# A change to a kernel

A Trainium2 kernel in Tile. Each change is traced through the code before it is run; then its result is given, and at the end why.

## The inputs

From the reference program:

~~~python
D_MODEL = 1024
BATCH = 1
SEQ = 1024
DEPTH = 1
MIX_WIDTH = D_MODEL
RWKV_WIDTH = MIX_WIDTH // 2
RWKV_HEAD = 64
RWKV_HEADS = RWKV_WIDTH // RWKV_HEAD
DECAY_LORA = 64
ICLR_LORA = 64
VMIX_LORA = 32
MLA_WIDTH = MIX_WIDTH - RWKV_WIDTH
MLA_V_HEAD = 64
MLA_HEADS = MLA_WIDTH // MLA_V_HEAD
MLA_NOPE = 64
MLA_ROPE = 32
Q_LORA = 384
KV_LORA = 256
ROPE_THETA = 10000.0
Q_BLOCK = 128
NORM_EPS = 1e-6
GN_EPS = 64e-5
SHIFT_WIDTH = 3 * RWKV_WIDTH + DECAY_LORA + ICLR_LORA
O_GR = SHIFT_WIDTH
O_CQ = O_GR + RWKV_WIDTH
O_CKV = O_CQ + Q_LORA
O_KR = O_CKV + KV_LORA
O_GM = O_KR + MLA_ROPE
IN_WIDTH = O_GM + MLA_WIDTH
kernel_name = 'hymba_rwkv7_mla_adaln_block'
_first_inputs = setup_inputs
~~~

The reference program's inputs, by name, type and shape:

~~~text
x: float32 [1, 1024, 1024]
c: float32 [1, 1024]
positions: int32 [1, 1024]
norm_g: float32 [1, 1024]
w_ada: float32 [1, 1024, 3072]
b_ada: float32 [1, 3072]
w_in: float32 [1, 1024, 3360]
w_vmix_down: float32 [0, 1024, 32]
mu_shift: float32 [1, 1664]
mu_vmix: float32 [0, 32]
w0: float32 [1, 512]
w_decay_up: float32 [1, 64, 512]
a0: float32 [1, 512]
w_iclr_up: float32 [1, 64, 512]
v0: float32 [0, 512]
w_vmix_up: float32 [0, 32, 512]
k_k: float32 [1, 512]
k_a: float32 [1, 512]
r_k: float32 [1, 8, 64]
lnx_w: float32 [1, 512]
lnx_b: float32 [1, 512]
q_norm_g: float32 [1, 384]
kv_norm_g: float32 [1, 256]
w_uq: float32 [1, 384, 768]
w_ukv: float32 [1, 256, 1024]
w_out: float32 [1, 1024, 1024]
final_g: float32 [1024]
~~~

## The kernel

This version passes the check below. Parts that the changes do not touch are left out, as marked.

~~~python
import math
from contextlib import ExitStack, contextmanager
import numpy as np
import concourse.bass as bass
import concourse.tile as tile
from concourse import mybir
from concourse._compat import with_exitstack
F32 = mybir.dt.float32
F32R = mybir.dt.float32r
BF16 = mybir.dt.bfloat16
I32 = mybir.dt.int32
AF = mybir.ActivationFunctionType
ALU = mybir.AluOpType
AX = mybir.AxisListType
PSUM = bass.MemoryType.PSUM
DRAM = bass.MemoryType.DRAM
P = 128
S = 1024
D = 1024
NK = D // P
HALF = 512
H = 8
NP = 4
RW = 512
C = 64
NC_ = S // C
O_LORA = 1536
O_GR = 1664
O_CQ = 2176
O_CKV = 2560
O_KR = 2816
O_GM = 2848
EPS = 1e-6
GN_EPS = 64e-5
KAPPA = math.exp(-0.5)
PRIO = 3000
QUICK = 30
BKR = 6
BV = 4
CB = {"GA": 10, "rq": 3, "KB": 2, "ST": 2, "N": 1}
AHEAD = 3
WRAW = 2
PREP = (0, 1, 2, 3, 4, 5, 7)
PROD = (8, 9, 13, 14)
TURN = (2, 3, 4, 5)
TMAT = (11, 13)
STEPS = (16, 16, 24, 24, 24, 24, 24, 24, 24, 24, 9)
RATE = (2.3, 2.3, 2, 2, 2, 2, 2, 2, 1.7, 0.7, 1)
SCALE = 96 ** -0.5
_COLS = [("c", 8), ("norm_g", 8), ("b_shift", 8), ("b_scale", 8), ("mu", 13), ("a0", 4), ("k_k", 4),
         ("k_a", 4), ("r_k", 4), ("lnx_w", 8), ("lnx_b", 8), ("q_g", 3), ("kv_g", 2),
         ("inv", 1), ("sgn", 1), ("hs_a", 1), ("hs_b", 1), ("ones", 1), ("pw", 1)]
_COL = {}
for _n, _k in _COLS:
    _COL[_n] = sum(k for _, k in _COLS[: len(_COL)])
NCOL = sum(k for _, k in _COLS)
_CST = [("ident", 128), ("blk", 128), ("cum", 128), ("m_a", 128), ("m_b", 128), ("caus", 128)]
_CS = {}
for _n, _k in _CST:
    _CS[_n] = (sum(k for _, k in _CST[: len(_CS)]), _k)
NCST = sum(k for _, k in _CST)
@with_exitstack
def hymba_kernel(ctx: ExitStack, tc: tile.TileContext, x, pos, cols, cst, winit, w_ada, b_gate, w_in, w_lora, w0,
                 w_uqn, w_uqr, w_k, w_v, w_out, final_g, out, dbg=None):
    nc = tc.nc
    V, A, G, T, SY = nc.vector, nc.scalar, nc.gpsimd, nc.tensor, nc.sync
    def tap(name, ap):
        if dbg is not None and name in dbg:
            SY.dma_start(dbg[name], ap)
    def pool(stack, name, bufs=1, **kw):
        if kw.get("space") is not DRAM:
            kw["reuse_waits"] = "tile"
        return stack.enter_context(tc.tile_pool(name=name, bufs=bufs, **kw))
    const = pool(ctx, "const")
    dram = pool(ctx, "dram", space=DRAM)
    colt = const.tile([P, NCOL], F32, name="colt")
    SY.dma_start(colt[:], cols)
    cstt = const.tile([P, NCST], F32, name="cstt")
    SY.dma_start(cstt[:], cst)
    def col(name, i=0):
        return colt[:, _COL[name] + i: _COL[name] + i + 1]
    def cs(name):
        a, n = _CS[name]
        return cstt[:, a: a + n]
    ident = cs("ident")
    identb = const.tile([P, P], BF16, name="identb")
    V.tensor_copy(identb[:], ident)
    causb = const.tile([P, P], BF16, name="causb")
    V.tensor_copy(causb[:], cs("caus"))
    rs = [const.tile([P, 8], F32, name=f"rs{i}") for i in range(2)]
    d_cos = dram.tile([P, S], F32, name="d_cos")
    d_sin = dram.tile([P, S], F32, name="d_sin")
    d_gate = dram.tile([1, D], F32, name="d_gate")
    d_bv = [dram.tile([P, S], F32, name=f"d_bv{p}") for p in range(NP)]
    d_y = [dram.tile([P, S], F32, name=f"d_y{p}") for p in range(NP)]
    d_gr = [dram.tile([P, S], F32, name=f"d_gr{p}") for p in range(NP)]
    d_gm = [dram.tile([P, S], F32, name=f"d_gm{p}") for p in range(NP)]
    d_c = [dram.tile([P, S], F32, name=f"d_c{p}") for p in range(5)]
    d_kr = dram.tile([2, 32, S], F32, name="d_kr")
    d_n = [dram.tile([32, 32, 32], F32, name=f"d_n{i}") for i in range(8)]
    d_w = [dram.tile([32, 32, 32], F32, name=f"d_w{i}") for i in range(8)]
    d_qr = dram.tile([2, H, 32, S], F32, name="d_qr")
    held = ExitStack()
    ch = pool(held, "ch", side="right")
    right = ExitStack()
    hpool = pool(right, "hT", side="right")
    wpool = pool(right, "wst", side="right")
    hTh = [hpool.tile([P, S], F32R, name=f"hTh{k}") for k in range(NK)]
    hTl = [hpool.tile([P, S], F32R, name=f"hTl{k}") for k in range(NK)]
    w_in_r = w_in.rearrange("(k p) n -> p k n", p=P)
    def load_w(c0, m, dst=wpool, nb=4):
        parts = []
        for q in range(2):
            ks = slice(q * 4, q * 4 + 4)
            raw = wpool.tile([P, 4, P], F32, tag="wraw", name="wraw", bufs=WRAW)
            hi = dst.tile([P, 4, P], F32R, tag="whi", name="whi", bufs=nb - 1)
            lo = dst.tile([P, 4, P], F32R, tag="wlo", name="wlo", bufs=nb - 1)
            SY.dma_start(raw[:, :, :m], w_in_r[:, ks, c0:c0 + m])
            A.copy(hi[:, :, :m], raw[:, :, :m])
            G.tensor_tensor(lo[:, :, :m], raw[:, :, :m], hi[:, :, :m].bitcast(F32), ALU.subtract)
            parts.append((hi, lo))
        return parts
    def mm3(ps, m, w, hsl, k, first, last):
        hi, lo = w[k // 4]
        a, b = hTh[k][:, hsl], hTl[k][:, hsl]
        T.matmul(ps[:m], lhsT=hi[:, k % 4, :m], rhs=a, start=first, stop=False)
        T.matmul(ps[:m], lhsT=hi[:, k % 4, :m], rhs=b, start=False, stop=False)
        T.matmul(ps[:m], lhsT=lo[:, k % 4, :m], rhs=a, start=False, stop=last)
    evp = pool(ctx, "evp")
    banks = ExitStack()
    psM = pool(banks, "psM", 2, space=PSUM)
    banks_a = ExitStack()
    psA = pool(banks_a, "psA", 2, space=PSUM)
    left = ExitStack()
    lwp = pool(left, "lwp")
    LW = lwp.tile([P, S], F32, name="LW")
    hpi = lwp.tile([P, 1], F32, name="hpi")
    V.memset(hpi[:], math.pi / 2)
    a0h = lwp.tile([P, 4], F32, name="a0h")
    V.tensor_scalar(a0h[:], colt[:, _COL["a0"]:_COL["a0"] + 4], 0.5, None, ALU.mult)
    kah = lwp.tile([P, 4], F32, name="kah")
    V.tensor_scalar(kah[:], colt[:, _COL["k_a"]:_COL["k_a"] + 4], 0.5, None, ALU.mult)
    kam = lwp.tile([P, 4], F32, name="kam")
    V.tensor_scalar(kam[:], kah[:], -1.0, 1.0, ALU.mult, ALU.add)
    omu = lwp.tile([P, 13], F32, name="omu")
# ... lines 146 to 148 left out
    def etile(nm):
        return evp.tile([P, HALF], F32, tag="e2", name=nm, bufs=3)
    def evac_shift(ti, dest):
        carry = []
        def f(h, ps):
            if dest is None:
                o = etile("pst")
            else:
                o = rkvp.tile([P, HALF], F32, tag="v" if dest[1] == "v" else "kr", name=f"rkv_{dest}_{h}",
                              bufs=BV if dest[1] == "v" else BKR)
                rkv[dest + (h,)] = o
            A.activation(o[:], ps[:], AF.Copy, scale=omu[:, ti:ti + 1])
            V.scalar_tensor_tensor(o[:, 1:], ps[:, 0:HALF - 1], col("mu", ti), o[:, 1:], ALU.mult, ALU.add)
            if h == 0:
                cy = evp.tile([P, 1], F32, tag="cy", name="cy", bufs=4)
                V.tensor_scalar(cy[:], ps[:, HALF - 1:HALF], col("mu", ti), None, ALU.mult)
                carry.append(cy)
            else:
                V.tensor_tensor(o[:, 0:1], o[:, 0:1], carry[0][:], ALU.add)
            if dest is None:
                hs = slice(h * HALF, (h + 1) * HALF)
                A.activation(LW[0:64, hs], o[0:64], AF.Tanh)
                A.copy(LW[64:128, hs], o[64:128])
        return f
    def evac_gate(dst):
        def f(h, ps):
            tg = etile("tg")
            A.activation(tg[:], ps[:], AF.Tanh, scale=0.5)
            V.scalar_tensor_tensor(tg[:], tg[:], 1.0, ps[:], ALU.add, ALU.mult)
            SY.dma_start(dst[:, h * HALF:(h + 1) * HALF], tg[:])
        return f
    cc = colt[:, _COL["c"]:_COL["c"] + 8]
    csil = const.tile([P, 8], F32, name="csil")
    A.activation(csil[:], cc, AF.Tanh, scale=0.5)
    V.scalar_tensor_tensor(csil[:], csil[:], 1.0, cc, ALU.add, ALU.mult)
    V.tensor_scalar(csil[:], csil[:], 0.5, None, ALU.mult)
    w_ada_r = w_ada.rearrange("(e p) n -> p e n", p=P)
    GROUP = [(O_LORA, evac_shift(12, None)), (RW, evac_shift(4, (0, "k"))), (0, evac_shift(0, (0, "r")))]
    with ExitStack() as s0:
        st = pool(s0, "st0")
        xt = [ch.tile([P, D], F32, tag=t, name=f"xt{i}", bufs=CB[t])
              for i, t in enumerate(("rq", "rq", "rq", "KB", "KB", "ST", "ST", "N"))]
        bs1 = st.tile([P, 8], F32, name="bs1")
        V.tensor_scalar(bs1[:], colt[:, _COL["b_scale"]:_COL["b_scale"] + 8], 1.0, None, ALU.add)
        def load_ada(kt):
            parts = []
            for q in range(4):
                t = ch.tile([P, 2, 2, P], F32, tag="GA", name="wa", bufs=CB["GA"])
                for g in range(2):
                    SY.dma_start(t[:, :, g, :], w_ada_r[:, 2 * q:2 * q + 2, g * D + kt * P:g * D + (kt + 1) * P])
                parts += [t[:, 0], t[:, 1]]
            return parts
        for i in range(8):
            SY.dma_start(xt[i][:], x[i * P:(i + 1) * P, :])
        wa = [load_ada(0)]
        ws = [load_w(c0, P, *a) for (c0, _), a in zip(GROUP, ((), (), (st, 3)))]
        for i in range(8):
            junk = st.tile([P, D], F32, tag="junk", name="junk")
            ss = st.tile([P, 1], F32, tag="ss", name="ss", bufs=8)
            A.activation(junk[:], xt[i][:], AF.Square, accum_out=ss[:])
            V.tensor_scalar(ss[:], ss[:], 1.0 / D, EPS, ALU.mult, ALU.add)
            G.tensor_tensor(ss[:], ss[:], col("pw"), ALU.pow)
            V.tensor_scalar(xt[i][:], xt[i][:], ss[:], None, ALU.mult)
        acc = [[(psM if m == 0 else psA).tile([P, HALF], F32, tag=t, name=f"acc{m}{h}", bufs=1 if m == 1 else 2)
                for h, t in enumerate(tags)] for m, tags in enumerate((("mm", "mm"), ("rc", "ry"), ("rt", "rt")))]
        for kt in range(NK):
            w = wa[kt]
            if kt + 1 < NK:
                wa.append(load_ada(kt + 1))
            ma = st.tile([P, 2, P], F32, tag="ma", name="ma", bufs=2)
            V.tensor_scalar(ma[:], w[0], csil[:, 0:1], None, ALU.mult)
            for e in range(1, 8):
                V.scalar_tensor_tensor(ma[:], w[e], csil[:, e:e + 1], ma[:], ALU.mult, ALU.add)
            mp = psA.tile([P, 2], F32, tag="rp", name="mp")
            T.matmul(mp[:, 0:1], lhsT=ma[:, 0, :], rhs=col("ones"), start=True, stop=True)
            T.matmul(mp[:, 1:2], lhsT=ma[:, 1, :], rhs=col("ones"), start=True, stop=True)
            sc = st.tile([P, 2], F32, tag="sc", name="sc", bufs=2)
            V.tensor_scalar(sc[:, 0:1], mp[:, 0:1], col("b_shift", kt), None, ALU.add)
            V.tensor_scalar(sc[:, 1:2], mp[:, 1:2], bs1[:, kt:kt + 1], col("norm_g", kt), ALU.add, ALU.mult)
            for h in range(2):
                hs = slice(h * HALF, (h + 1) * HALF)
                tp = psA.tile([P, HALF], F32, tag="rp", name="tp")
                for j in range(4):
                    T.transpose(tp[:, j * P:(j + 1) * P], xt[h * 4 + j][:, kt * P:(kt + 1) * P], ident)
                hf = st.tile([P, HALF], F32, tag="hf", name="hf", bufs=2)
                A.activation(hf[:], tp[:], AF.Identity, scale=sc[:, 1:2], bias=sc[:, 0:1])
                A.copy(hTh[kt][:, hs], hf[:])
                V.tensor_tensor(hTl[kt][:, hs], hf[:], hTh[kt][:, hs].bitcast(F32), ALU.subtract)
                for m in range(3):
                    mm3(acc[m][h], P, ws[m], hs, kt, kt == 0, kt == NK - 1)
        for m in range(3):
            for h in range(2):
                GROUP[m][1](h, acc[m][h])
    for k in range(NK):
        tap(f"hT{k}", hTh[k][:].bitcast(F32))
    tap("LW", LW[:])
    def proj(c0, m, evac):
        def steps(w):
            for h in range(2):
                ps = psM.tile([P, HALF], F32, tag="mm", name="mm")
                for k in range(NK):
                    mm3(ps, m, w, slice(h * HALF, (h + 1) * HALF), k, k == 0, k == NK - 1)
                    if k == NK - 1:
                        evac(h, ps)
                    yield
        return lambda: load_w(c0, m), steps
    def shift_tile(p, nm):
        ti = {"r": 0, "k": 4, "v": 8}[nm] + p
        return proj(ti * P, P, evac_shift(ti, (p, nm)))
    def latent(which, c0, n, base):
        def ev(i):
            def f(h, ps):
                cr = etile("craw")
                A.copy(cr[:], ps[:])
                SY.dma_start(d_c[base + i][:, h * HALF:(h + 1) * HALF], cr[:])
                sq = etile("csq")
                A.activation(sq[:], ps[:], AF.Square)
                sp = psM.tile([P, 4], F32, tag="mm", name="lps")
                for j in range(4):
                    T.matmul(sp[:, j:j + 1], lhsT=sq[:, j * P:(j + 1) * P], rhs=col("ones"), start=True, stop=True)
                r = rs[which][:, h * 4:h * 4 + 4]
                if i == 0:
                    V.tensor_copy(r, sp[:])
                else:
                    V.tensor_tensor(r, r, sp[:], ALU.add)
                if i == n - 1:
                    V.tensor_scalar(r, r, 1.0 / (n * P), EPS, ALU.mult, ALU.add)
                    G.tensor_tensor(r, r, col("pw").to_broadcast([P, 4]), ALU.pow)
            return f
        return [proj(c0 + i * P, P, ev(i)) for i in range(n)]
    def tables():
        lim = 3.1415925
        for h in range(2):
            hs = slice(h * HALF, (h + 1) * HALF)
            pi_ = etile("pi_")
            SY.dma_start(pi_[:].bitcast(I32), pos[:, hs].to_broadcast([P, HALF]))
            ang = etile("ang")
            V.tensor_copy(ang[:], pi_[:].bitcast(I32))
            V.tensor_scalar(ang[:], ang[:], col("inv"), None, ALU.mult)
            nn = etile("nn")
            V.tensor_scalar(nn[:], ang[:], 1.0 / (2 * math.pi), 12582912.0, ALU.mult, ALU.add)
            V.tensor_scalar(nn[:], nn[:], 12582912.0, None, ALU.subtract)
            for part in (6.25, 0.033203125, 2 * math.pi - 6.25 - 0.033203125):
                V.scalar_tensor_tensor(ang[:], nn[:], -part, ang[:], ALU.mult, ALU.add)
            V.tensor_scalar(ang[:], ang[:], lim, -lim, ALU.min, ALU.max)
            V.scalar_tensor_tensor(nn[:], ang[:], -1.0, ang[:], ALU.mult, ALU.max)
            A.activation(nn[:], nn[:], AF.Sin, scale=-1.0, bias=hpi[:])
            A.activation(ang[:], ang[:], AF.Sin, scale=col("sgn"))
            SY.dma_start(d_cos[:, hs], nn[:])
            SY.dma_start(d_sin[:, hs], ang[:])
    def rotate(x, n, hs, dst, tile=None, tabs=None):
        swap = [(i + 16) % 32 for i in range(32)]
        tile = tile or (lambda nm, dt=F32: evp.tile([P, HALF], dt, tag="e2", name=nm, bufs=3))
        x = x[0:n]
        y = tile("rot")[0:n]
        V.stream_shuffle(y, x, swap)
        for i, (t, d) in enumerate(((x, d_cos), (y, d_sin))):
            if tabs is None:
                tab = tile("tab")[0:n]
                SY.dma_start(tab, d[0:n, hs])
            else:
                tab = tabs[i][:, hs]
            V.tensor_tensor(t, t, tab, ALU.mult)
        V.tensor_tensor(x, x, y, ALU.add)
        hi = tile("rh", F32R)[0:n]
        lo = tile("rl", F32R)[0:n]
        A.copy(hi, x)
        V.tensor_tensor(lo, x, hi.bitcast(F32), ALU.subtract)
        SY.dma_start(dst[0], hi.bitcast(F32))
        SY.dma_start(dst[1], lo.bitcast(F32))
    def krope():
        def ev(h, ps):
            hs = slice(h * HALF, (h + 1) * HALF)
            kr = etile("kraw")
            A.copy(kr[0:32], ps[0:32])
            rotate(kr, 32, hs, [d_kr[j, :, hs] for j in range(2)])
        return proj(O_KR, 32, ev)
    tm = pool(left, "tm")
    TTs = [ch.tile([P, 8, C], F32, name=f"TT{i}") for i in range(2)]
# ... lines 328 to 330 left out
    def t2(nm, shape=(P, 8, C)):
        return tm.tile(list(shape), F32, tag="t2", name=nm, bufs=5)
    def flat(t):
        return t[:].rearrange("p c t -> p (c t)")
    def prep(un):
        p, h = un["p"], un["h"]
        hs = slice(h * HALF, (h + 1) * HALF)
        cp = slice(p * P, (p + 1) * P)
        r, k = (rkv.pop((p, n, h)) for n in "rk")
        wl = tm.tile([P, P], F32, tag="wl", name="wl", bufs=2)
        SY.dma_start(wl[:], w_lora[:, cp])
        w0b = tm.tile([P, P], F32, tag="w0b", name="w0b", bufs=2)
# ... lines 343 to 346 left out
        ps = psA.tile([P, 4, P], F32, tag="rp", name="zps")
# ... lines 348 to 354 left out
        ps = psA.tile([P, HALF], F32, tag="rp", name="nps")
# ... lines 356 to 358 left out
        rn = tm.tile([P, 8], F32, tag="rn", name="rn", bufs=2)
# ... lines 360 to 362 left out
        ps = psA.tile([P, HALF], F32, tag="rp", name="aps")
# ... lines 364 to 371 left out
        ps = psA.tile([P, 8, C], F32, tag="rp", name="cps")
        for i in range(4):
            T.matmul(flat(ps)[:, i * P:(i + 1) * P], lhsT=z[:, i, :], rhs=cs("cum"), start=True, stop=True)
        E = tm.tile([P, 8, C + 1], F32, tag="E", name="E")
# ... lines 376 to 379 left out
        eL = ch.tile([P, 8], F32, tag="eL", name="eL", bufs=4)
        G.tensor_copy(eL[:], E[:, :, C])
        yield
        ps = psA.tile([P, HALF], F32, tag="rp", name="kps")
# ... lines 384 to 387 left out
        kb = tm.tile([P, 8, 2, C], F32, tag="kb", name="kb", bufs=2)
        rq = ch.tile([P, 8, 2, C], F32, tag="rq", name="rq", bufs=CB["rq"])
# ... lines 390 to 400 left out
        ps = psA.tile([P, HALF], F32, tag="rp", name="bps")
# ... lines 402 to 408 left out
    def products(un, q, s):
        p, h, kb, rq = un["p"], un["h"], un["kb"], un["rq"]
        ps = psA.tile([P, 4, P], F32, tag="rp", name="gps")
# ... lines 412 to 417 left out
        ga = ch.tile([P, 4, P], F32, tag="GA", name="GA", bufs=CB["GA"])
# ... lines 419 to 424 left out
    def alloc_b(un):
        un["KB"] = ch.tile([P, 2, 8, C], F32, tag="KB", name="KB", bufs=CB["KB"])
        un["ST"] = ch.tile([P, 8, 2, C], F32, tag="ST", name="ST", bufs=CB["ST"])
    def turn_kb(un, s):
        ps = psA.tile([P, 8, C], F32, tag="rt", name="tps")
        rows = slice(s * 64, s * 64 + 64)
        for c in range(8):
            T.transpose(ps[:, c, :], un["kb"][rows, c, :, :].rearrange("p a t -> p (a t)"), ident[rows, rows])
        A.activation(un["KB"][:, s], ps[:], AF.Copy, scale=col("hs_b" if s else "hs_a"))
    def turn_v(un, q):
        qs = slice(q * 4, q * 4 + 4)
        ps = psA.tile([64, 4, P], F32, tag="rt", name="vps")
        for i in range(4):
            c = q * 4 + i
            T.transpose(ps[:, i, :], un["v"][:, c * C:(c + 1) * C], ident)
        A.copy(un["ST"][64:128, qs, 0, :], ps[:, :, 0:64])
        A.copy(un["ST"][0:64, qs, 1, :], ps[:, :, 64:128])
    def invert(un):
        i = 2 * un["p"] + un["h"]
        N = ch.tile([P, 32, 32], F32, tag="N", name="N", bufs=CB["N"])
        for q in range(4):
            SY.dma_start(N[q * 32:(q + 1) * 32], d_n[i][:])
        W = ch.tile([P, 8, 32], F32, tag="W", name="W")
        SY.dma_start(W[:].rearrange("p i t -> p (i t)"), winit)
        tp = ch.tile([P, 128], F32, tag="wtmp", name="wtmp")
# ... lines 450 to 458 left out
    def fetch(un):
        i = 2 * un["p"] + un["h"]
        TT = un["TT"] = TTs[un["h"]]
        dw = d_w[i][:].rearrange("(s c b) i j -> s b i c j", s=2, b=2)
        W1 = ch.tile([P, 8, 32], F32, tag="W1", name="W1")
        T1 = un["T1"] = ch.tile([P, 8, 32], F32, tag="T1", name="T1")
        for s in range(2):
            a = s * 64
            SY.dma_start(W1[a:a + 32], dw[s, 0])
            SY.dma_start(TT[a + 32:a + 64, :, 32:64], dw[s, 1])
            SY.dma_start(TT[a:a + 32, :, 0:32], dw[s, 0])
            V.transpose(flat(T1)[a:a + 32], flat(W1)[a:a + 32])
    def tmat(un):
        GA, TT, T1 = un["GA"], un["TT"], un["T1"]
        ps = psA.tile([P, 8, 32], F32, tag="rt", name="y1ps")
# ... lines 474 to 478 left out
        Y1 = ch.tile([P, 8, 32], F32, tag="Y1", name="Y1")
# ... lines 480 to 482 left out
        ps = psA.tile([P, 8, 32], F32, tag="rt", name="y2ps")
# ... lines 484 to 495 left out
    def quick():
        with tc.high_priority(offset=QUICK):
            yield
    def chain(un, nxt):
# ... lines 500 to 506 left out
        rcs = psA.tile([P, 2, 3, C], F32, tag="rc", name="rc", bufs=1)
        Y = un["Y"] = psA.tile([P, 8, C], F32, tag="ry", name="Y", bufs=1)
        for c in range(8):
# ... lines 510 to 513 left out
            UV = ch.tile([P, 2, C], F32, tag="UV", name="UV", bufs=3)
            X = ch.tile([P, C], F32, tag="X", name="X", bufs=2)
            last = c == 7 and nxt is None
            with quick():
# ... lines 518 to 520 left out
                if not last:
                    Sd = ch.tile([P, C], F32, tag="Sd", name="Sd", bufs=2)
# ... lines 523 to 545 left out
    def post(un):
        p, h, Y = un["p"], un["h"], un["Y"]
        hs = slice(h * HALF, (h + 1) * HALF)
        ys = evp.tile([P, 8, C], F32, tag="p2", name="ys", bufs=2)
        A.copy(ys[:], Y[:])
        s1 = evp.tile([P, 8], F32, tag="s1", name="s1")
# ... lines 552 to 555 left out
        y2 = evp.tile([P, 8, C], F32, tag="p2", name="y2", bufs=2)
        A.activation(y2[:], ys[:], AF.Square)
        s2 = evp.tile([P, 8], F32, tag="s2", name="s2")
# ... lines 559 to 562 left out
        for _ in range(3):
            yield
        for q in range(2):
            last = p == NP - 1 and h == 1
            ps = (psM if last else psA).tile([64, 4, P], F32, tag="mm" if last else "rt", name="ytps")
# ... lines 568 to 574 left out
        bv = evp.tile([P, HALF], F32, tag="p2", name="bv", bufs=2)
# ... lines 576 to 578 left out
        gr = evp.tile([P, HALF], F32, tag="p2", name="gr", bufs=2)
# ... lines 580 to 583 left out
    def gate_r(p):
        return proj(O_GR + p * P, P, evac_gate(d_gr[p]))
    def gate_m(p):
        return proj(O_GM + p * P, P, evac_gate(d_gm[p]))
    st2 = ExitStack()
    lat = {}
    def split_to(hi, lo, src, hi_eng="act", lo_eng="dve"):
        if hi_eng == "act":
            A.copy(hi, src)
        else:
            G.tensor_scalar(hi, src, 1.0, 1.0, ALU.mult, ALU.mult)
        (V if lo_eng == "dve" else G).tensor_tensor(lo, src, hi.bitcast(F32), ALU.subtract)
    def load_c(which, n, base, nm):
        chi = [cpool.tile([P, S], F32R, name=f"{nm}h{i}") for i in range(n)]
        clo = [cpool.tile([P, S], F32R, name=f"{nm}l{i}") for i in range(n)]
        for h in range(2):
            hs = slice(h * HALF, (h + 1) * HALF)
            if which:
                ps = psM.tile([P, HALF], F32, tag="mm", name="rps")
# ... lines 603 to 614 left out
    def load_up(w, g, n, c0, m, tag, raws, his, bufs=1):
        hi = his.tile([P, n, m], F32R, tag=tag + "h", name=tag + "h", bufs=bufs)
        lo = his.tile([P, n, m], F32R, tag=tag + "l", name=tag + "l", bufs=bufs)
        for k in range(n):
            raw = raws(tag + "r")[:, :m]
            SY.dma_start(raw, w[k * P:(k + 1) * P, c0:c0 + m])
            G.tensor_scalar(raw, raw, col(g, k), 1.0, ALU.mult, ALU.mult)
            split_to(hi[:, k], lo[:, k], raw)
        return hi, lo
    def up(ps, n, w, c0, m, ct, hs):
        hi, lo = w
        chi, clo = ct
        for k in range(n):
            T.matmul(ps, lhsT=hi[:, k, c0:c0 + m], rhs=chi[k][:, hs], start=k == 0, stop=False)
            T.matmul(ps, lhsT=hi[:, k, c0:c0 + m], rhs=clo[k][:, hs], start=False, stop=False)
            T.matmul(ps, lhsT=lo[:, k, c0:c0 + m], rhs=chi[k][:, hs], start=False, stop=k == n - 1)
            if k < n - 1:
                yield
    def load_qk(hp, raws=etile):
        return (load_up(w_k, "kv_g", 2, hp * P, P, "wk", raws, b1), load_up(w_uqn, "q_g", 3, hp * P, P, "wq", raws, b1))
    def heads_qk(hp, w):
        wk, wq = w
        for n, w, ct, dst in ((2, wk, lat["ckv"], KT), (3, wq, lat["cq"], QT)):
            for h in range(2):
                hs = slice(h * HALF, (h + 1) * HALF)
                ps = psM.tile([P, HALF], F32, tag="mm", name="qkps")
# ... lines 641 to 649 left out
    KT, QT = [], []
    def qk_tiles(pool, b):
        KT.append(pool.tile([96, 2, 2, S], F32R, name=f"kt{b}"))
        QT.append(pool.tile([96, 2, 2, S], F32R, name=f"qt{b}"))
        for s in range(2):
            G.dma_start(KT[b][64:96, s], d_kr[:].rearrange("j r t -> r j t"))
    def latents():
        nonlocal cpool, b1
        left.close()
        cpool = pool(st2, "cT")
        b1 = pool(st2, "b1")
        lat["cq"] = load_c(0, 3, 0, "cq")
        yield
        lat["ckv"] = load_c(1, 2, 3, "ckv")
        yield
        lat["wr"] = [load_up(w_uqr, "q_g", 3, 0, P, "wq", etile, b1)]
        yield
    def values():
        nonlocal Vt
        right.close()
        Vt = pool(st2, "vt").tile([P, 8, NP, 2, 2, C], F32R, name="Vt")
        ckv = lat["ckv"]
        with ExitStack() as s2:
            b2 = pool(s2, "b2v")
            def raws(nm):
                return b2.tile([P, HALF], F32, tag="raw", name=nm, bufs=4)
            def qrope(i, h):
                hs = slice(h * HALF, (h + 1) * HALF)
                ps = psM.tile([P, HALF], F32, tag="mm", name="qrps")
                yield from up(ps[:], 3, lat["wr"][i], 0, P, lat["cq"], hs)
                q1 = b2.tile([P, HALF], F32, tag="q1", name="q1", bufs=2)
                A.copy(q1[:], ps[:])
                rotate(q1, P, hs, [d_qr[j, 4 * i:4 * i + 4, :, hs].rearrange("h r t -> (h r) t") for j in range(2)],
                       lambda nm, dt=F32: b2.tile([P, HALF], dt, tag=nm, name=nm, bufs=2), tabs)
                yield
# ... lines 685 to 687 left out
            for d in (d_cos, d_sin):
                tabs.append(b2.tile([P, S], F32, name="tabs", tag="tabs", bufs=2))
                SY.dma_start(tabs[-1][:], d[:])
            yield from qrope(0, 0)
            for i in range(8):
                ps = psM.tile([P, HALF], F32, tag="mm", name="vps")
# ... lines 694 to 714 left out
    def gate_row():
        for q in range(4):
            qs = slice(q * 256, (q + 1) * 256)
            ag = wpool.tile([P, 256], F32, tag="ag", name="ag")
            for e in range(8):
                wg = wpool.tile([P, 256], F32, tag="wg", name="wg", bufs=2)
# ... lines 721 to 723 left out
                if e == 0:
                    V.tensor_scalar(ag[:], wg[:], csil[:, 0:1], None, ALU.mult)
                else:
                    V.scalar_tensor_tensor(ag[:], wg[:], csil[:, e:e + 1], ag[:], ALU.mult, ALU.add)
            gs = wpool.tile([1, 256], F32, tag="gs", name="gs")
            SY.dma_start(gs[:], b_gate[:, qs])
            gp = psM.tile([1, 256], F32, tag="mm", name="gp")
            T.matmul(gp[:], lhsT=col("ones"), rhs=ag[:], start=True, stop=True)
            V.tensor_tensor(gs[:], gp[:], gs[:], ALU.add)
            V.tensor_scalar(gs[:], gs[:], 0.5, None, ALU.mult)
            SY.dma_start(d_gate[:, qs], gs[:])
        yield
    tiles = [shift_tile(0, "v"), shift_tile(1, "k"), shift_tile(1, "r"), shift_tile(1, "v")]
# ... lines 737 to 739 left out
    def filler():
        ws = [tiles[0][0]()]
        gr = gate_row()
        for i, (_, steps) in enumerate(tiles):
            if i + 1 < len(tiles):
                ws.append(tiles[i + 1][0]())
            if i == 9:
                tables()
            if i >= 4:
                next(gr, None)
            if i == len(tiles) - 1:
                while not turned:
                    yield
                la = latents()
                for j, _ in enumerate(steps(ws[i])):
                    if j % 3 == 0:
                        next(la, None)
                    yield
            else:
                yield from steps(ws[i])
        yield from values()
    def after(n):
        at_ = {}
        def put(j, f):
            at_.setdefault(j, []).append(f)
        if n < 8:
            g = prep(units[n])
            for j in PREP:
                put(j, lambda g=g: next(g, None))
            for j, (q, s) in zip(PROD, ((0, 0), (0, 1), (1, 0), (1, 1))):
                put(j, lambda q=q, s=s: products(units[n], q, s))
            put(PROD[3], lambda: invert(units[n]))
        if 1 <= n < 9:
            un = units[n - 1]
            put(0, lambda: alloc_b(un))
            put(1, lambda: fetch(un))
            for j, (f, a) in zip(TURN, ((turn_kb, 0), (turn_kb, 1), (turn_v, 0), (turn_v, 1))):
                put(j, lambda f=f, a=a: f(un, a))
            g2 = tmat(un)
# ... lines 779 to 788 left out
    for n in range(11):
        at_ = after(n)
        rec = chain(units[n - 2], units[n - 1] if n % 2 == 0 else None) if 2 <= n < 10 else None
        for j in range(STEPS[n]):
            if rec is not None:
                next(rec, None)
            for f in at_.pop(j, ()):
                f()
            if n == 8 and j == TURN[3]:
                turned.append(1)
            debt += RATE[n]
            while debt >= 1:
                next(fill, None)
                debt -= 1
        assert not at_, at_.keys()
    for _ in fill:
        pass
    held.close()
    banks_a.close()
    for p in range(NP):
        tap(f"y{p}", d_y[p][:])
        tap(f"gm{p}", d_gm[p][:])
    for p in range(5):
        tap(f"c{p}", d_c[p][:])
    tap("cos", d_cos[:])
    tap("sin", d_sin[:])
    yp_pool = pool(ctx, "yp", side="right")
    yg = [yp_pool.tile([P, S], F32, name=f"yg{p}") for p in range(NP)]
    st3 = ExitStack()
    qk_tiles(pool(st3, "qk1", side="right"), 1)
    at = pool(st3, "at", 2, side="right")
    psB = pool(banks, "psB", space=PSUM)
    rss = b1.tile([P, 8], F32, name="rss")
    V.tensor_scalar(rss[:], rs[0][:], SCALE, None, ALU.mult)
    rsn = b1.tile([P, 8], F32, name="rsn")
    V.tensor_scalar(rsn[:], rs[0][:], -SCALE, None, ALU.mult)
    PTs = {}
    def scores(hp, s, i):
        qh, ql = (QT[hp % 2][:, s, j] for j in range(2))
        kh, kl = (KT[hp % 2][:, s, j] for j in range(2))
        n = (i + 1) * P
        qs = slice(i * P, (i + 1) * P)
        sp = psB.tile([P, S], F32, tag="s", name="sp", bufs=2)
        for a in range(0, n, HALF):
            e = min(n, a + HALF)
            lastp = e == n
            T.matmul(sp[:, a:e], lhsT=qh[:, qs], rhs=kh[:, a:e], start=True, stop=False)
            T.matmul(sp[:, a:e], lhsT=qh[:, qs], rhs=kl[:, a:e], start=False, stop=False)
            T.matmul(sp[:, a:e], lhsT=ql[:, qs], rhs=kh[:, a:e], start=False, stop=not lastp)
            if lastp:
                T.matmul(sp[:, n - P:n], lhsT=identb[:], rhs=causb[:], start=False, stop=True)
        mx = at.tile([P, 1], F32, tag="mx", name="mx", bufs=4)
        V.reduce_max(mx[:], sp[:, 0:n], axis=AX.X)
        V.tensor_scalar(mx[:], mx[:], rsn[:, i:i + 1], None, ALU.mult)
        pr = at.tile([P, S], F32, tag="pr", name="pr", bufs=3)
        sm = at.tile([P, 1], F32, tag="sm", name="sm", bufs=4)
        A.activation(pr[:, 0:n], sp[:, 0:n], AF.Exp, scale=rss[:, i:i + 1], bias=mx[:], accum_out=sm[:])
        V.reciprocal(sm[:], sm[:])
        G.tensor_scalar(pr[:, 0:n], pr[:, 0:n], sm[:], 1.0, ALU.mult, ALU.mult)
        return pr
    def turn(hp, s, i, pr):
        g, b = i // 2, i % 2
        if b == 0:
            PTs[hp, s, g] = [[at.tile([P, 4, 256], F32R, tag=f"PT{w}", name=f"PT{w}", bufs=3) for w in "hl"]
                             for _ in range(0, i + 2, 4)]
        bs = slice(b * P, (b + 1) * P)
        for j0 in range(0, i + 1, 4):
            m = min(4, i + 1 - j0)
            th, tl = PTs[hp, s, g][j0 // 4]
            tp = psB.tile([P, 4, P], F32, tag="tp", name="tp", bufs=2)
            for j in range(m):
                T.transpose(tp[:, j, :], pr[:, (j0 + j) * P:(j0 + j + 1) * P], ident)
            A.copy(th[:, 0:m, bs], tp[:, 0:m])
            V.tensor_tensor(tl[:, 0:m, bs], tp[:, 0:m], th[:, 0:m, bs].bitcast(F32), ALU.subtract)
    def mix(hp, s, g):
        nj = 2 * g + 2
        yp = yg[hp]
        PT = PTs.pop((hp, s, g))
        op = psM.tile([P, 256], F32, tag="mm", name="op")
        for j in range(nj):
            a = P if j == nj - 1 else 0
            th, tl = PT[j // 4]
            lw = Vt[:, j, hp, s, :, :].rearrange("p a d -> p (a d)")
            T.matmul(op[:, a:256], lhsT=lw, rhs=th[:, j % 4, a:256], start=j == 0, stop=False)
            T.matmul(op[:, a:256], lhsT=lw, rhs=tl[:, j % 4, a:256], start=False, stop=j == nj - 1)
        gs = slice(g * 256, (g + 1) * 256)
        main = slice(s * 64, s * 64 + 64)
        rest = slice(64 - s * 64, 128 - s * 64)
        oc = evp.tile([P, 256], F32, tag="p2", name="oc", bufs=2)
        A.copy(oc[main], op[rest])
        V.tensor_tensor(oc[main], op[main], oc[main], ALU.add)
        G.tensor_tensor(yp[main, gs], oc[main], yp[main, gs], ALU.mult)
    def attend(hp):
        SY.dma_start(yg[hp][:], d_gm[hp][:])
        for s in range(2):
            for i in range(8):
                queue.append((hp, s, i, scores(hp, s, i)))
                if len(queue) > AHEAD:
                    drain()
    def drain():
        hp, s, i, pr = queue.pop(0)
        turn(hp, s, i, pr)
        if i % 2:
            mix(hp, s, i // 2)
    queue = []
    for hp in range(NP):
        if hp + 1 < NP:
            for _ in heads_qk(hp + 1, load_qk(hp + 1)):
                pass
        with tc.high_priority(offset=PRIO):
            attend(hp)
    with tc.high_priority(offset=PRIO):
        while queue:
            drain()
    st3.close()
    st2.close()
    banks.close()
    for p in range(NP):
        tap(f"yg{p}", yg[p][:])
    o1 = pool(ctx, "o1")
    psC = pool(ctx, "psC", 8, space=PSUM)
    gb = o1.tile([P, D], F32, name="gb")
    SY.dma_start(gb[:], d_gate[:].to_broadcast([P, D]))
    fg = o1.tile([P, D], F32, name="fg")
    SY.dma_start(fg[:], final_g.to_broadcast([P, D]))
    yh = [o1.tile([P, S], F32R, name=f"yh{k}") for k in range(8)]
    yl = [o1.tile([P, S], F32R, name=f"yl{k}") for k in range(8)]
    wo = {}
    for n in range(2):
        for k in range(8):
            if n == 0:
                if k < 4:
                    yr = o1.tile([P, S], F32, tag="yr", name="yr", bufs=2)
                    SY.dma_start(yr[:], d_y[k][:])
                else:
                    yr = yg[k - 4]
                for h in range(2):
                    hs = slice(h * HALF, (h + 1) * HALF)
                    split_to(yh[k][:, hs], yl[k][:, hs], yr[:, hs])
            raw = o1.tile([P, HALF], F32, tag="wor", name="wor", bufs=2)
            SY.dma_start(raw[:], w_out[k * P:(k + 1) * P, n * HALF:(n + 1) * HALF])
            G.tensor_tensor(raw[:], raw[:], gb[:, n * HALF:(n + 1) * HALF], ALU.mult)
            hi = o1.tile([P, HALF], F32R, tag="woh", name="woh", bufs=10)
            lo = o1.tile([P, HALF], F32R, tag="wol", name="wol", bufs=10)
            split_to(hi[:], lo[:], raw[:])
            wo[n, k] = (hi, lo)
    def omm(ps, n, k, i, first, last):
        ts_ = slice(i * P, (i + 1) * P)
        hi, lo = wo[n, k]
        T.matmul(ps, lhsT=yh[k][:, ts_], rhs=hi[:], start=first, stop=False)
        T.matmul(ps, lhsT=yh[k][:, ts_], rhs=lo[:], start=False, stop=False)
        T.matmul(ps, lhsT=yl[k][:, ts_], rhs=hi[:], start=False, stop=last)
    pso = [psC.tile([P, HALF], F32, tag="po", name="po") for _ in range(8)]
# ... lines 942 to 945 left out
    for i in range(8):
        xr = o1.tile([P, D], F32, tag="xr", name="xr", bufs=8)
        SY.dma_start(xr[:], x[i * P:(i + 1) * P, :])
        xo.append(xr)
        V.tensor_tensor(xr[:, 0:HALF], xr[:, 0:HALF], pso[i][:], ALU.add)
    for i in range(8):
        ps = psC.tile([P, HALF], F32, tag="po", name="po")
# ... lines 953 to 956 left out
        jk = o1.tile([P, D], F32, tag="jk", name="jk", bufs=1)
        ss = o1.tile([P, 1], F32, tag="oss", name="oss", bufs=2)
        A.activation(jk[:], xr[:], AF.Square, accum_out=ss[:])
        V.tensor_scalar(ss[:], ss[:], 1.0 / D, EPS, ALU.mult, ALU.add)
        G.tensor_tensor(ss[:], ss[:], col("pw"), ALU.pow)
        V.scalar_tensor_tensor(xr[:], xr[:], ss[:], fg[:], ALU.mult, ALU.mult)
        SY.dma_start(out[i * P:(i + 1) * P, :], xr[:])
def _layout(inputs):
    f = {k: np.asarray(v) for k, v in inputs.items()}
    def c(v):
        return np.ascontiguousarray(v)
    def colpack(v):
        return v.reshape(-1, P).T
    def two(v):
        return np.repeat(v.reshape(H, 1, 64), 2, axis=1).reshape(-1)
    ada = f["b_ada"][0]
    parts = {
        "c": f["c"][0], "norm_g": f["norm_g"][0], "b_shift": ada[:D], "b_scale": ada[D:2 * D], "mu": f["mu_shift"][0],
        "a0": f["a0"][0], "k_k": f["k_k"][0], "k_a": f["k_a"][0], "r_k": f["r_k"][0].reshape(-1),
        "lnx_w": two(f["lnx_w"][0]), "lnx_b": two(f["lnx_b"][0]), "q_g": f["q_norm_g"][0], "kv_g": f["kv_norm_g"][0],
# ... lines 977 to 979 left out
    parts["inv"] = np.tile(inv.astype(np.float32), 8)
    parts["sgn"] = np.tile(np.repeat(np.array([-1.0, 1.0], np.float32), 16), 4)
    parts["hs_a"] = half
    parts["hs_b"] = half[::-1]
    parts["ones"] = np.ones(P, np.float32)
    parts["pw"] = np.full(P, -0.5, np.float32)
    cols = c(np.concatenate([colpack(parts[n]) for n, _ in _COLS], axis=1).astype(np.float32, copy=False))
    i = np.arange(P)
    same = (i[:, None] // 64) == (i[None, :] // 64)
    m, s, t = (i // 64)[:, None], (i % 64)[:, None], (i % 64)[None, :]
    tri = np.where((i // 64)[None, :] == 0, s < t, s <= t)
    one = np.float32(1)
    cst = {
        "ident": np.eye(P), "blk": same, "cum": same & (i[:, None] <= i[None, :]),
        "m_a": tri * np.where(m == 0, 0.5, 1.0), "m_b": tri * np.where(m == 0, 1.0, 0.5),
        "caus": np.where(i[None, :] > i[:, None], -1e30, 0.0),
    }
    w = np.zeros((4, 32, 8, 32), np.float32)
    for q in range(4):
        w[q, :, np.arange(8), 4 * np.arange(8) + q] = one
    cst = c(np.concatenate([cst[n].astype(np.float32) for n, _ in _CST], axis=1))
    uq = f["w_uq"][0].reshape(384, H, 96)
    ukv = f["w_ukv"][0].reshape(256, H, 128)
    return {
        "x": c(f["x"][0]), "pos": c(f["positions"].reshape(1, S)), "cols": cols, "cst": cst,
        "winit": w.reshape(P, 256),
        "w_ada": c(f["w_ada"][0]), "b_gate": c(ada[2 * D:].reshape(1, D)), "w_in": c(f["w_in"][0]),
# ... lines 1007 to 1011 left out
def kernel(**inputs):
    import concourse.bacc as _bacc
    from concourse.bass_utils import run_bass_kernel_spmd as _run
    arrays = _layout(inputs)
    nc = _bacc.Bacc("TRN2", target_bir_lowering=False, num_devices=1)
    args = [nc.dram_tensor(f"in_{n}", a.shape, mybir.dt.from_np(a.dtype), kind="ExternalInput").ap()
            for n, a in arrays.items()]
    out = nc.dram_tensor("out_0", (S, D), F32, kind="ExternalOutput").ap()
    with tile.TileContext(nc) as tc:
        hymba_kernel(tc, *args, out)
    r = _run(nc, [{f"in_{n}": a for n, a in arrays.items()}], core_ids=[0])
    return r.results[0]["out_0"].reshape(1, S, D)
~~~

## The check

Each version is built for the chip and then run in the instruction-level simulator with its race detector on. The run must end, and the outputs must be finite and agree with the reference within bounds. A version can fail by a data race, a semaphore race, a deadlock, NaN or inf, wrong values, a read of memory that it has not written, or a refusal by the build. The simulator fills memory that was never written with NaN and refuses most reads of bytes that still belong to an earlier tile. Tile gives a tile its slot at its first write; tiles of one tag take their slots in the order in which the code first writes them, while other ready work may be reordered; a deadlock over slots is found when the kernel is built.

## Change 1, to the kernel above

~~~diff
--- before.py
+++ after.py
@@ -35,10 +35,11 @@
 KAPPA = math.exp(-0.5)
 PRIO = 3000
 QUICK = 30
+MAD = 5
 BKR = 6
 BV = 4
 CB = {"GA": 10, "rq": 3, "KB": 2, "ST": 2, "N": 1}
-AHEAD = 3
+AHEAD = 2
 WRAW = 2
 PREP = (0, 1, 2, 3, 4, 5, 7)
 PROD = (8, 9, 13, 14)
@@ -76,7 +77,6 @@
     colt = const.tile([P, NCOL], F32, name="colt")
     SY.dma_start(colt[:], cols)
     cstt = const.tile([P, NCST], F32, name="cstt")
-    SY.dma_start(cstt[:], cst)
     def col(name, i=0):
         return colt[:, _COL[name] + i: _COL[name] + i + 1]
     def cs(name):
@@ -84,9 +84,7 @@
         return cstt[:, a: a + n]
     ident = cs("ident")
     identb = const.tile([P, P], BF16, name="identb")
-    V.tensor_copy(identb[:], ident)
     causb = const.tile([P, P], BF16, name="causb")
-    V.tensor_copy(causb[:], cs("caus"))
     rs = [const.tile([P, 8], F32, name=f"rs{i}") for i in range(2)]
     d_cos = dram.tile([P, S], F32, name="d_cos")
     d_sin = dram.tile([P, S], F32, name="d_sin")
@@ -108,11 +106,11 @@
     hTh = [hpool.tile([P, S], F32R, name=f"hTh{k}") for k in range(NK)]
     hTl = [hpool.tile([P, S], F32R, name=f"hTl{k}") for k in range(NK)]
     w_in_r = w_in.rearrange("(k p) n -> p k n", p=P)
-    def load_w(c0, m, dst=wpool, nb=4):
+    def load_w(c0, m, dst=wpool, nb=4, src=wpool, nr=WRAW):
         parts = []
         for q in range(2):
             ks = slice(q * 4, q * 4 + 4)
-            raw = wpool.tile([P, 4, P], F32, tag="wraw", name="wraw", bufs=WRAW)
+            raw = src.tile([P, 4, P], F32, tag="wraw", name="wraw", bufs=nr)
             hi = dst.tile([P, 4, P], F32R, tag="whi", name="whi", bufs=nb - 1)
             lo = dst.tile([P, 4, P], F32R, tag="wlo", name="wlo", bufs=nb - 1)
             SY.dma_start(raw[:, :, :m], w_in_r[:, ks, c0:c0 + m])
@@ -198,44 +196,66 @@
                     SY.dma_start(t[:, :, g, :], w_ada_r[:, 2 * q:2 * q + 2, g * D + kt * P:g * D + (kt + 1) * P])
                 parts += [t[:, 0], t[:, 1]]
             return parts
-        for i in range(8):
+        def load_x(i):
             SY.dma_start(xt[i][:], x[i * P:(i + 1) * P, :])
-        wa = [load_ada(0)]
-        ws = [load_w(c0, P, *a) for (c0, _), a in zip(GROUP, ((), (), (st, 3)))]
-        for i in range(8):
-            junk = st.tile([P, D], F32, tag="junk", name="junk")
             ss = st.tile([P, 1], F32, tag="ss", name="ss", bufs=8)
-            A.activation(junk[:], xt[i][:], AF.Square, accum_out=ss[:])
+            A.activation(hTl[i][:], xt[i][:], AF.Square, accum_out=ss[:])
             V.tensor_scalar(ss[:], ss[:], 1.0 / D, EPS, ALU.mult, ALU.add)
             G.tensor_tensor(ss[:], ss[:], col("pw"), ALU.pow)
             V.tensor_scalar(xt[i][:], xt[i][:], ss[:], None, ALU.mult)
+        def modulation(kt):
+            w = wa.pop(kt)
+            ma = st.tile([P, 2, P], F32, tag="ma", name="ma", bufs=2)
+            V.tensor_scalar(ma[:], w[0], csil[:, 0:1], None, ALU.mult)
+            for e in range(1, MAD):
+                V.scalar_tensor_tensor(ma[:], w[e], csil[:, e:e + 1], ma[:], ALU.mult, ALU.add)
+            for e in range(MAD, 8):
+                G.tensor_scalar(w[e], w[e], csil[:, e:e + 1], 1.0, ALU.mult, ALU.mult)
+            mp = psA.tile([P, 2], F32, tag="rp", name="mp")
+            for g in range(2):
+                for i, m in enumerate(w[MAD:] + [ma]):
+                    T.matmul(mp[:, g:g + 1], lhsT=m[:, g, :], rhs=col("ones"), start=i == 0, stop=i == 8 - MAD)
+            sc = st.tile([P, 2], F32, tag="sc", name="sc", bufs=3)
+            V.tensor_scalar(sc[:, 0:1], mp[:, 0:1], col("b_shift", kt), None, ALU.add)
+            V.tensor_scalar(sc[:, 1:2], mp[:, 1:2], bs1[:, kt:kt + 1], col("norm_g", kt), ALU.add, ALU.mult)
+            scs[kt] = sc
+        def turn_x(kt, h):
+            hs = slice(h * HALF, (h + 1) * HALF)
+            sc = scs[kt]
+            tp = psA.tile([P, HALF], F32, tag="rp", name="tp")
+            for j in range(4):
+                T.transpose(tp[:, j * P:(j + 1) * P], xt[h * 4 + j][:, kt * P:(kt + 1) * P], ident)
+            hf = st.tile([P, HALF], F32, tag="hf", name="hf", bufs=2)
+            A.activation(hf[:], tp[:], AF.Identity, scale=sc[:, 1:2], bias=sc[:, 0:1])
+            A.copy(hTh[kt][:, hs], hf[:])
+            V.tensor_tensor(hTl[kt][:, hs], hf[:], hTh[kt][:, hs].bitcast(F32), ALU.subtract)
+        wa, scs = {}, {}
+        wa[0] = load_ada(0)
+        for i in range(4):
+            load_x(i)
+        SY.dma_start(cstt[:], cst)
+        V.tensor_copy(identb[:], ident)
+        V.tensor_copy(causb[:], cs("caus"))
+        ws = [load_w(GROUP[0][0], P), load_w(GROUP[1][0], P, src=st)]
+        wa[1] = load_ada(1)
+        for i in range(4, 8):
+            load_x(i)
+        ws.append(load_w(GROUP[2][0], P, st, 3, st))
         acc = [[(psM if m == 0 else psA).tile([P, HALF], F32, tag=t, name=f"acc{m}{h}", bufs=1 if m == 1 else 2)
                 for h, t in enumerate(tags)] for m, tags in enumerate((("mm", "mm"), ("rc", "ry"), ("rt", "rt")))]
-        for kt in range(NK):
-            w = wa[kt]
-            if kt + 1 < NK:
-                wa.append(load_ada(kt + 1))
-            ma = st.tile([P, 2, P], F32, tag="ma", name="ma", bufs=2)
-            V.tensor_scalar(ma[:], w[0], csil[:, 0:1], None, ALU.mult)
-            for e in range(1, 8):
-                V.scalar_tensor_tensor(ma[:], w[e], csil[:, e:e + 1], ma[:], ALU.mult, ALU.add)
-            mp = psA.tile([P, 2], F32, tag="rp", name="mp")
-            T.matmul(mp[:, 0:1], lhsT=ma[:, 0, :], rhs=col("ones"), start=True, stop=True)
-            T.matmul(mp[:, 1:2], lhsT=ma[:, 1, :], rhs=col("ones"), start=True, stop=True)
-            sc = st.tile([P, 2], F32, tag="sc", name="sc", bufs=2)
-            V.tensor_scalar(sc[:, 0:1], mp[:, 0:1], col("b_shift", kt), None, ALU.add)
-            V.tensor_scalar(sc[:, 1:2], mp[:, 1:2], bs1[:, kt:kt + 1], col("norm_g", kt), ALU.add, ALU.mult)
-            for h in range(2):
-                hs = slice(h * HALF, (h + 1) * HALF)
-                tp = psA.tile([P, HALF], F32, tag="rp", name="tp")
-                for j in range(4):
-                    T.transpose(tp[:, j * P:(j + 1) * P], xt[h * 4 + j][:, kt * P:(kt + 1) * P], ident)
-                hf = st.tile([P, HALF], F32, tag="hf", name="hf", bufs=2)
-                A.activation(hf[:], tp[:], AF.Identity, scale=sc[:, 1:2], bias=sc[:, 0:1])
-                A.copy(hTh[kt][:, hs], hf[:])
-                V.tensor_tensor(hTl[kt][:, hs], hf[:], hTh[kt][:, hs].bitcast(F32), ALU.subtract)
-                for m in range(3):
-                    mm3(acc[m][h], P, ws[m], hs, kt, kt == 0, kt == NK - 1)
+        seq = [(0, 0), (1, 0), (0, 1), (1, 1)] + [(kt, h) for kt in range(2, NK) for h in range(2)]
+        modulation(0)
+        turn_x(*seq[0])
+        for i, (kt, h) in enumerate(seq):
+            if i + 1 < len(seq):
+                k2 = seq[i + 1][0]
+                if k2 not in scs:
+                    modulation(k2)
+                    if k2 + 1 < NK:
+                        wa[k2 + 1] = load_ada(k2 + 1)
+                turn_x(*seq[i + 1])
+            for m in range(3):
+                mm3(acc[m][h], P, ws[m], slice(h * HALF, (h + 1) * HALF), kt, kt == 0, kt == NK - 1)
         for m in range(3):
             for h in range(2):
                 GROUP[m][1](h, acc[m][h])
@@ -813,7 +833,7 @@
     tap("cos", d_cos[:])
     tap("sin", d_sin[:])
     yp_pool = pool(ctx, "yp", side="right")
-    yg = [yp_pool.tile([P, S], F32, name=f"yg{p}") for p in range(NP)]
+    yg = {}
     st3 = ExitStack()
     qk_tiles(pool(st3, "qk1", side="right"), 1)
     at = pool(st3, "at", 2, side="right")
@@ -878,7 +898,10 @@
         A.copy(oc[main], op[rest])
         V.tensor_tensor(oc[main], op[main], oc[main], ALU.add)
         G.tensor_tensor(yp[main, gs], oc[main], yp[main, gs], ALU.mult)
+        if g == 3 and s == 1 and hp < 2:
+            SY.dma_start(d_gm[hp][:], yp[:])
     def attend(hp):
+        yg[hp] = yp_pool.tile([P, S], F32, name=f"yg{hp}", tag="yg", bufs=2)
         SY.dma_start(yg[hp][:], d_gm[hp][:])
         for s in range(2):
             for i in range(8):
@@ -904,7 +927,7 @@
     st2.close()
     banks.close()
     for p in range(NP):
-        tap(f"yg{p}", yg[p][:])
+        tap(f"yg{p}", (yg[p] if p > 1 else d_gm[p])[:])
     o1 = pool(ctx, "o1")
     psC = pool(ctx, "psC", 8, space=PSUM)
     gb = o1.tile([P, D], F32, name="gb")
@@ -917,9 +940,9 @@
     for n in range(2):
         for k in range(8):
             if n == 0:
-                if k < 4:
+                if k < 6:
                     yr = o1.tile([P, S], F32, tag="yr", name="yr", bufs=2)
-                    SY.dma_start(yr[:], d_y[k][:])
+                    SY.dma_start(yr[:], (d_y[k] if k < 4 else d_gm[k - 4])[:])
                 else:
                     yr = yg[k - 4]
                 for h in range(2):
~~~

### Trace

1. Hunks in order.
- Constants: `MAD = 5` is new; `AHEAD` goes 3 to 2.
- The `cstt` DMA, `identb` and `causb` writes move from the head into stage 0.
- `load_w` gains `src`, `nr`; the tag `wraw` may live in `st`.
- Stage 0: `junk` is dropped and Square goes to `hTl[i]`; `modulation` splits the sum over e between V (0..4) and G plus PE (5..7); `wa` and `scs` become dicts; `sc` bufs go 2 to 3; the (kt, h) order changes.
- `yg` becomes a dict of tiles under tag `yg`, bufs=2; head pairs 0 and 1 are spilled to `d_gm`.
- The tail reads k=4,5 from `d_gm[0..1]`.

2. Constants moved. Who reads `cstt`, `identb`, `causb` before the new writes? `ident = cs("ident")` is only a slice. Between the head and stage 0 the printed code reads `colt` only (`a0h`, `kah`, `csil`); lines 146 to 148 are left out, after `omu`, and are not guessed at. The first PE read is `T.transpose(..., ident)` in `turn_x(0,0)`, after `SY.dma_start(cstt[:], cst)` in code order. Closed.

3. Square into `hTl[i]`. `A.activation(hTl[i][:], xt[i][:], AF.Square, accum_out=ss[:])`: the output is F32R [128,1024], the input F32 [128,1024]. Is an F32R output legal on ScalarE? `A.copy(hTh[kt][:, hs], hf[:])` writes F32R from the same engine. `accum_out` stays F32 in `ss`. If the write rounds, the value is junk, so the sum matters only: the Trainium skill's table page says the accumulator adds the fp32 results. Does the junk survive into a read? `hTl[kt][:, hs]` is overwritten by V in `turn_x` for both h before mm3 reads that half. For kt=0, h=0: Square on hTl[0], then the subtract writes columns 0:512, mm3 reads those; h=1 likewise. WAW across A and V is a tracked dependency. All eight tiles are overwritten, k=0..7. Closed.

4. `load_x` order and `ss` bufs=8: eight tiles in total. `xt` tags: rq 3, KB 2, ST 2, N 1, within CB. `bs1` and `ss` stay in `st`.

5. Slots of GA. `load_ada` makes 4 tiles per kt; GA has 10 slots. load_ada(0) takes 4, load_ada(1) takes 8 in all. modulation(0) runs first; then seq[1]=(1,0): k2=1 not in scs, so modulation(1) and then load_ada(2): 12 tiles, the last two need slots of wa[0], whose last readers are in modulation(0): V, G and the mp matmuls, all earlier in code. Next i=1: k2=0 in scs; i=2: k2=1 in scs; i=3: k2=2: modulation(2) pops wa[2], then load_ada(3). The pattern continues: modulation(7) has k2+1=8, not < 8, no load. `wa.pop(kt)` finds 0..7 each exactly once. No wait on later code: closed.

6. Is w[e] in the tile legal for G in place? `parts += [t[:, 0], t[:, 1]]` are [P,2,P] views; w[5] is q=2's second, w[6], w[7] are q=3. `G.tensor_scalar(w[e], w[e], csil[:, e:e+1], 1.0, mult, mult)`: SBUF only, with a pointer scalar and an immediate, the same form as `G.tensor_scalar(raw, raw, col(g, k), 1.0, ...)`. Then `w[MAD:] + [ma]` is 3+1=4 entries; i runs 0..3; `stop=i == 8 - MAD` is i==3. Right count. `m[:, g, :]` is [P,128] F32 lhsT, with `ones` [P,1]. The sum over e and p is complete: 0..4 in ma, 5..7 by PE.

7. PSUM accumulation in `mp`. Group g=0 opens on column 0, closes after 4, then g=1 starts with start=True on column 1 of the same bank. The start clears bits, not data, over the bank (the Trainium skill, PSUM page). Group 0 is finished, so column 0's data stays. Loops are g outside, i inside: not interleaved. Closed.

8. `rp` slots: psA default bufs=2. The bank budget: mm 2, rc 1, ry 1, rt 2, rp 2 = 8, unchanged. Order mp0, tp(0,0), mp1, tp(1,0), tp(0,1), tp(1,1), mp2, tp(2,0)... Each rp tile's readers come directly: mp by V into sc; tp by A into hf. No reader depends on a later rp tile. tp(0,1) needs sc[0], alive? `sc` bufs=3: sc0, sc1 live through (1,1); sc2 at i=3, third slot, sc3 takes sc0 after its last use in turn_x(0,1). Closed. `hf` bufs=2 as before.

9. mm3 order per accumulator: acc[m][0] gets kt 0,1,2,...; acc[m][1] gets kt 0,1,2...: start at kt 0 first, stop at kt 7 last. With kt==0 first in each h. Banks differ between h: `mm` two slots, rc/ry, rt two. Closed. turn_x(next) precedes mm3(current): it writes other half or other tile, so no overwrite.

10. `load_w` slots. GROUP[0]: whi in wpool, bufs nb-1=3, 2 tiles; raw in wpool. GROUP[1]: dst=wpool, src=st: whi tiles 3 and 4 in wpool while 3 slots! Does this deadlock? `load_w(GROUP[0])` allocates 2 whi tiles, `load_w(GROUP[1])` 2 more, 4 with bufs=3. The before code: ws with args (), (), (st, 3): the same two in wpool with nb=4, also 4 tiles at bufs 3. That passes, so `nb - 1` must be reconciled: with 3 slots the fourth tile would wait for the release of the first, whose readers include mm3 at kt=0..3 for ws[0] k//4=0. The first half tile hi is read at k=0..3 only; tile four (GROUP[1] second half) is first read at k=4. So it frees after kt=3's mm3 of both h, just in time for kt=4, m=1. In the new order: ws[0] first half is last read at (3,1), and its mm3 is issued before (4,0)'s ws[1] second half read. PE order: (3,1) mm3, (4,0) mm3. turn_x(4,0) precedes, independent of it. But what queues behind the blocked write?

11. The blocked write is `A.copy(hi)` and `G` lo of GROUP[1] second half; its raw DMA is to st `wraw`, nr=2. In code it precedes load_x(4..7) on SY and ScalarE, and GROUP[2]. Does the in-order engine deadlock? Tile schedules ready work around it: other ready work may be reordered, and same-tag first writes keep order. Same-tag successors: GROUP[2] uses st's `whi` (own pool, bufs 2, 2 tiles), fine. But GROUP[2]'s raw is `src=st`, tag `wraw`, with nr=2: st raws are GROUP[1] first, GROUP[1] second, GROUP[2] first, GROUP[2] second. Slots: A = GROUP[1] first, B = GROUP[1] second. B is read by the blocked A.copy, released only after mm3 at (3,1). GROUP[2] first takes A when GROUP[1] first's copy and subtract are done. GROUP[2] second needs a third: A again, after GROUP[2] first's copy, whose hi slots in st are free. If slots are released individually, the second reuses A; B stays held. GROUP[2] second is read at k=4 anyway. In the old code the same case arose in wpool: six raws over WRAW=2, with the fourth held. No cycle: even if GROUP[2] second waited for B, it needs only mm3 through (3,1), which uses k 0..3 of ws[0], ws[1], ws[2] first halves.

12. `yg` ring. attend(hp) makes yg[hp], bufs=2: yg2's first write is the DMA in attend(2), needing yg0 released. yg0's accessors: mix up to (0,1,3) and the spill. With AHEAD=2, are all of head pair 0's drains issued before attend(2)? After attend(0) the queue holds 2 entries; they drain during attend(1)'s first pushes. mix(0,1,3) runs at i=7's drain, inside attend(1). Yes: before yg2. yg1 likewise during attend(2), before yg3. Mix reads `yg[hp]` by entry's hp. The spill condition g==3, s==1, hp<2 is the last mix of the head pair: all 1024 columns of both row halves are written. Closed.

13. Spill to `d_gm[hp]` after reading d_gm[hp] into yg: DRAM tile WAR, long since done, and RAW ordered by the data. The tail reads `d_gm[k-4]` for k=4,5 into `yr`; yg[2], yg[3] for k=6,7. DRAM tiles are tracked as for d_y. `tap` has dbg None. `yp_pool` belongs to ctx, open through the tail. Closed.

14. AHEAD=2: `pr` bufs=3, queue reaches 3 after append, then drain. Scores i+3's pr follows drain. Fewer live than before: previously 4 in queue at append with bufs 3; the fourth pr needed the first's turn, written after it in code. Now it fits. PT bufs 3 is unchanged in order.

15. Space: st loses `junk` (4 KiB) and gains `wraw` two at 2 KiB = 4 KiB, plus 8 bytes for a third sc; yg loses 8 KiB. `wraw` of wpool stays. The total cannot be formed with lines left out, but growth is about a padded unit.

16. Weighed: nothing found that fails. The riskiest new access is GROUP[2]'s raw in `st` behind the blocked GROUP[1] half; it closes by `w[k // 4]`, since the held half is needed only from kt=4. The other is the yg0 slot for yg2, closed by the drain inside attend(1). The forecast is a pass.

Verdict before the run: it passes the check (chance of passing: 85 in 100).

### Result

The version passed the check.

## Why change 1 passed

A near version deadlocked:

~~~text
DeadlockException: Deadlock detected!
Tile yg2_6985 (needed by I-8208, InstDMACopy from kernel.py::882) is waiting for a slot of tag 'yg' of pool 'yp' (bufs=2); all of that tag's slots are held by yg0_6983, yg1_6984.
Tile oc_8507 (needed by I-8508, InstTensorCopy from kernel.py::878) is waiting for a slot of tag 'p2' of pool 'evp' (bufs=2); all of that tag's slots are held by oc_8374, oc_8434.
Tile op_8629 (needed by I-8630, InstMatmult from kernel.py::872) is waiting for a slot of tag 'mm' of pool 'psM' (bufs=2); all of that tag's slots are held by op_8494, op_8568.
[cut]
~~~

From that version to this one (the hunks that bear on the fault; 7 others are left out):

~~~diff
--- before.py
+++ after.py
@@ -814,5 +834,5 @@
     tap("sin", d_sin[:])
     yp_pool = pool(ctx, "yp", side="right")
-    yg = [yp_pool.tile([P, S], F32, name=f"yg{p}", tag="yg", bufs=2) for p in range(NP)]
+    yg = {}
     st3 = ExitStack()
     qk_tiles(pool(st3, "qk1", side="right"), 1)
@@ -879,5 +899,8 @@
         V.tensor_tensor(oc[main], op[main], oc[main], ALU.add)
         G.tensor_tensor(yp[main, gs], oc[main], yp[main, gs], ALU.mult)
+        if g == 3 and s == 1 and hp < 2:
+            SY.dma_start(d_gm[hp][:], yp[:])
     def attend(hp):
+        yg[hp] = yp_pool.tile([P, S], F32, name=f"yg{hp}", tag="yg", bufs=2)
         SY.dma_start(yg[hp][:], d_gm[hp][:])
         for s in range(2):
@@ -918,7 +941,7 @@
         for k in range(8):
             if n == 0:
-                if k < 4:
+                if k < 6:
                     yr = o1.tile([P, S], F32, tag="yr", name="yr", bufs=2)
-                    SY.dma_start(yr[:], d_y[k][:])
+                    SY.dma_start(yr[:], (d_y[k] if k < 4 else d_gm[k - 4])[:])
                 else:
                     yr = yg[k - 4]
~~~

The weak place is the `yg` ring: four head pairs over `bufs=2`. `yg2` can be written only after every access to `yg0`. Here the last access to `yg0` is `SY.dma_start(d_gm[hp][:], yp[:])`, issued under `if g == 3 and s == 1 and hp < 2`. With `AHEAD = 2`, two entries of head pair 0 remain after `attend(0)`; both drain in `attend(1)`, before `attend(2)`. The tail then uses `if k < 6` and reads `d_gm[k - 4]` for k = 4 and 5, so it touches only `yg[2]` and `yg[3]`.

The near version already had the two-slot tag, but its tail took `yr = yg[k - 4]` for k = 4 to 7 and had no spill. `yg0` and `yg1` thus stayed held until the tail, whose `yh`/`yl` writes lie in `o1`, opened after `st2.close()`, so likely after attention. Hence "Tile yg2_6985 ... held by yg0_6983, yg1_6984". The `oc` and `op` waits likely follow: `mix` of head pair 2 needs `yg2`, so `p2` and then `mm` fill.

The rule, which the message fits: a slot frees only after the tile's last access. Moving the `tile()` call into `attend` alone would not free it, since a slot is taken at first write.

On a chip. No chip run of this version is shown, and a pass in the simulator leaves that open.

The trace in hindsight. Steps 12 and 13 decide: head pair 0's drains fall inside `attend(1)`, and k = 4, 5 come from `d_gm` while 6, 7 come from `yg`. Recounted: 4 tiles per `load_ada` give 12 against 10 slots; the `mp` sum is 3 + 1 = 4 products; the four `yg` tiles of 4 KiB become two, saving 8 KiB.

Step 16 credits only "the drain inside attend(1)" for the `yg0` slot; the tail's `k < 6` is needed as well, as the near version shows. Step 11 rested on the scheduler passing ready work around the blocked `whi` write; the result settles that doubt for the build. Step 2 left lines 146 to 148 open and step 15 formed no total; the pass settles both for this check.

To carry over. When tiles kept for a late phase are cut to a ring of fewer slots, list every access of each early tile to the end of the kernel, and check that none of them has to wait for the write that reuses its slot. A spill helps only if the late reader is switched to the spilled copy.
